# A change to a kernel

A Trainium2 kernel in Tile. Each change is traced through the code before it is run; then its result is given, and at the end why.

## The inputs

From the reference program:

~~~python
D_MODEL = 1024
BATCH = 1
SEQ = 2048
DEPTH = 1
N_META = 16
BLOCK = 128
PAD = BLOCK - N_META
HEAD_DIM = 64
SB_HEADS = 8
SB_WIDTH = SB_HEADS * HEAD_DIM
SWA_Q_HEADS = 16
SWA_KV_HEADS = 2
SWA_GROUP = SWA_Q_HEADS // SWA_KV_HEADS
SWA_WIDTH = SWA_Q_HEADS * HEAD_DIM
SWA_KV_WIDTH = SWA_KV_HEADS * HEAD_DIM
WINDOW = 128
ROPE_THETA = 10000.0
RMS_EPS = 1e-6
SPLITS = (SB_WIDTH, SB_WIDTH, SB_WIDTH, SWA_WIDTH, SWA_KV_WIDTH, SWA_KV_WIDTH, SB_WIDTH, SWA_WIDTH, D_MODEL, D_MODEL)
IN_COLS = sum(SPLITS)
kernel_name = "hybrid_stickbreak_swa_sink_gated"
_drawn_inputs = setup_inputs
def setup_inputs(seed: int = 0) -> dict:
    key = jax.random.key(seed)
    ks = jax.random.split(key, 10)
    f32 = jnp.float32
    x = jax.random.normal(ks[0], (BATCH, SEQ, D_MODEL), f32)
    meta_tokens = jax.random.normal(ks[1], (N_META, D_MODEL), f32)
    norm_gain = 1.0 + 0.02 * jax.random.normal(ks[2], (DEPTH, D_MODEL), f32)
    w_in = jax.random.normal(ks[3], (DEPTH, D_MODEL, IN_COLS), f32) * D_MODEL ** -0.5
    w_branch_sb = jax.random.normal(ks[4], (DEPTH, SB_WIDTH, D_MODEL), f32) * SB_WIDTH ** -0.5
    w_branch_swa = jax.random.normal(ks[5], (DEPTH, SWA_WIDTH, D_MODEL), f32) * SWA_WIDTH ** -0.5
    w_out = jax.random.normal(ks[6], (DEPTH, D_MODEL, D_MODEL), f32) * D_MODEL ** -0.5
    attn_sinks = jax.random.normal(ks[7], (DEPTH, SWA_Q_HEADS), f32)
    final_norm_gain = 1.0 + 0.02 * jax.random.normal(ks[8], (D_MODEL,), f32)
    return {"x": x, "meta_tokens": meta_tokens, "norm_gain": norm_gain, "w_in": w_in,
            "w_branch_sb": w_branch_sb, "w_branch_swa": w_branch_swa, "w_out": w_out,
            "attn_sinks": attn_sinks, "final_norm_gain": final_norm_gain}
def setup_inputs(seed=0):
    import zlib
    import numpy as np
    out = dict(_drawn_inputs(seed))
    spreads = {}
    factors = {'meta_tokens': 4.942, 'norm_gain': 8.0, 'attn_sinks': 8.0, 'final_norm_gain': 3.0}
    for name, (base, spread) in spreads.items():
        noise = np.random.default_rng([zlib.crc32(name.encode()), seed]).standard_normal(out[name].shape)
        drawn = base * np.exp(spread * noise) if base else spread * noise
        out[name] = __import__('jax').numpy.asarray(drawn.astype(out[name].dtype))
    for name, factor in factors.items():
        out[name] = (out[name] * factor).astype(out[name].dtype)
    return out
~~~

## The kernel

This version passes the check below. Parts that the changes do not touch are left out, as marked.

~~~python
from contextlib import ExitStack
import concourse.bass as bass
import concourse.tile as tile
from concourse import mybir
from concourse._compat import with_exitstack
F32 = mybir.dt.float32
F32R = mybir.dt.float32r
I32 = mybir.dt.int32
AF = mybir.ActivationFunctionType
ALU = mybir.AluOpType
AX = mybir.AxisListType
PSUM = bass.MemoryType.PSUM
DRAM = bass.MemoryType.DRAM
P = 128
D = 1024
KT = D // P
SEQ = 2048
NM = 16
GT = 512
RW = GT + NM
NB = SEQ // P
EPS = 1e-6
# ... lines 23 to 30 left out
AB = 6
QW = 6.0
SB = 4
FAST = 16
IDLE = 13
PLAIN = 2
FIRST = (2.0, 3.0)
C_SBQ, C_SBK, C_SBV, C_SWQ, C_SWK, C_SWV, C_SBZ, C_SWZ, C_GSB, C_GSW = (
    0, 512, 1024, 1536, 2560, 2688, 2816, 3328, 4352, 5376)
def f32(ap):
    return ap.bitcast(F32)
@with_exitstack
def tile_kernel(ctx, tc, x, xt, meta, metat, gain, w_in, w_sb, w_sw, w_out, sinks, fgain,
                cost, sint, ident_c, sel_c, out):
    nc = tc.nc
    V, A, G, T = nc.vector, nc.scalar, nc.gpsimd, nc.tensor
    def DMA(dst, src):
        return nc.sync.dma_start(*(t.bitcast(F32) if t.dtype == F32R else t for t in (dst, src)))
    ctx.enter_context(tc.manual_schedule(engines={mybir.EngineType.PE}))
    cp = ctx.enter_context(tc.tile_pool(name="const", bufs=1, side="left"))
    dp = ctx.enter_context(tc.tile_pool(name="dram", bufs=1, space=DRAM))
    pp = ctx.enter_context(tc.tile_pool(name="ps", bufs=1, space=PSUM))
    def ps(tag):
        return pp.tile([P, 512], F32, tag=tag, name="ps_" + tag, bufs={"g": 2, "z": 2, "t": 2, "o": 2}[tag])
# ... lines 55 to 61 left out
    cp.tile([P, 88], F32, name="pad")
# ... lines 63 to 67 left out
    vm = cp.tile([P, 4, 2, P], F32R, name="vm")
    wm = [cp.tile([P, GT], F32R, name=f"wm{i}") for i in range(2)]
# ... lines 70 to 76 left out
    def dram(name, shape, dt=F32):
        return dp.tile(shape, dt, tag=name, name=name)
# ... lines 79 to 102 left out
    def evac_split(h, l, acc, scale=1.0):
        A.activation(h, acc, AF.Copy, scale=scale)
        V.scalar_tensor_tensor(l, acc, scale, f32(h), op0=ALU.mult, op1=ALU.subtract)
    def rsqrt(r, ssq, pool, mid=lambda: None, t=None):
        V.tensor_scalar(ssq, ssq, 1.0 / D, EPS, op0=ALU.mult, op1=ALU.add)
        A.activation(r, ssq, AF.Ln)
        A.activation(r, r, AF.Exp, scale=-0.5)
# ... lines 110 to 112 left out
        V.tensor_tensor(t, r, r, op=ALU.mult)
        V.tensor_tensor(t, t, ssq, op=ALU.mult)
        V.tensor_scalar(t, t, -0.5, 1.5, op0=ALU.mult, op1=ALU.add)
        V.tensor_tensor(r, r, t, op=ALU.mult)
    clock = [0.0]
    def weave(main, side, ratio, credit=0.0):
# ... lines 119 to 140 left out
        for _ in chain(*gens):
            pass
    wp = ctx.enter_context(tc.tile_pool(name="w", bufs=1, side="right"))
# ... lines 144 to 146 left out
        raw = wp.tile([P, KT, P], F32, tag="raw", name="raw", bufs=2)[:, :w.shape[2], :]
# ... lines 148 to 153 left out
        wh, wl = (wp.tile([P, KT, P], F32R, tag=t, name=t, bufs=3)[:, :n, :] for t in ("wh", "wl"))
        key = w.name, c0
        if key in kept:
# ... lines 157 to 159 left out
        raw = load(c0, w) if raw is None else raw
# ... lines 161 to 184 left out
        V.tensor_tensor(a, a, b, op=ALU.mult)
        h, l = ring(), ring()
        A.copy(h, a)
        V.tensor_tensor(l, a, f32(h), op=ALU.subtract)
# ... lines 189 to 194 left out
        V.tensor_tensor(t, h, l, op=ALU.mult)
        h, l = h.bitcast(F32R), l.bitcast(F32R)
        A.copy(h, t)
        V.tensor_tensor(l, t, f32(h), op=ALU.subtract)
# ... lines 199 to 201 left out
        V.tensor_tensor(l, t, f32(h), op=ALU.subtract)
    def slots(tiles):
        it = iter(tiles)
        return lambda: next(it)
    def columns(t):
        return t.rearrange("p a b c -> p (a b c)")
# ... lines 208 to 212 left out
        for name, kk, g in (("b11", k, ga), ("b21", k + HK, ga), ("t1", k, gb), ("b22", k + HK, gb)):
# ... lines 214 to 216 left out
        b11, b21, b12, b22 = (stg() for _ in names)
# ... lines 218 to 223 left out
        t3 = free()
        V.tensor_tensor(t3, b22, b12, op=ALU.subtract)
        V.tensor_tensor(b12, b12, b11, op=ALU.subtract)
        part_split(*blk["t1", k], b12)
        part_split(*blk["b22", k], b22)
        V.tensor_tensor(b22, b22, b12, op=ALU.subtract)
        V.tensor_tensor(b21, b21, b22, op=ALU.subtract)
# ... lines 231 to 239 left out
        w = [wp.tile([P, KT, P], F32R, tag=t, name=t, bufs=3) for t in ("wh", "wl")]
        parts = [[t[:, i * HK:(i + 1) * HK] for t in w] for i in range(2)]
        for (h, l), src in zip(parts, srcs):
            A.copy(h, src)
        for (h, l), src in zip(parts, srcs):
# ... lines 245 to 253 left out
        V.tensor_tensor(r, low[0], low[1], op=ALU.add)
        V.tensor_tensor(q, r, one[0], op=ALU.subtract)
        yield
        w = fill(r, q)
        V.tensor_tensor(q, one[1], q, op=ALU.subtract)
        V.tensor_tensor(r, one[0], low[0], op=ALU.subtract)
# ... lines 260 to 263 left out
        V.tensor_tensor(r, low2[0], low2[1], op=ALU.add)
        V.tensor_tensor(q, r, two[0], op=ALU.subtract)
        yield
        w = fill(r, low[1])
        V.tensor_tensor(r, two[1], q, op=ALU.subtract)
        yield w
        w = fill(q, r)
        V.tensor_tensor(q, two[0], low2[0], op=ALU.subtract)
        yield w
        yield fill(q, low2[1])
    def branch_by_pairs(groups, blk, ahead, part, bank, new, gate_of, before, during, early):
        ga, gb = groups
        n, m = iter(range(14)), iter(range(14))
        def product(acc, w, name, start=False, stop=False):
            wh, wl = w
            for k in range(HK):
                h, l = blk[name, k]
                T.matmul(acc, lhsT=wh[:, k, :], rhs=h, start=start and k == 0, stop=False, skip_group_check=True)
                T.matmul(acc, lhsT=wh[:, k, :], rhs=l, start=False, stop=False, skip_group_check=True)
                T.matmul(acc, lhsT=wl[:, k, :], rhs=h, start=False, stop=stop and k == HK - 1, skip_group_check=True)
# ... lines 284 to 291 left out
        def close(d, z, w):
            gt = gate_of(d, ga)
            product(z, w, "t4", stop=True)
            t = part[d, ga] = new(d, ga)
            V.tensor_tensor(t, z, gt, op=ALU.mult)
# ... lines 297 to 301 left out
        rest = lambda: None
        for c in (0, 4):
# ... lines 304 to 345 left out
            if early:
                product(zb, ahead[0][0], "t2")
                keep(b, gb, zb)
            close(a + 1, za, w[1])
            w = step()
            if not early:
                product(zb, w[0], "t2")
                keep(b, gb, zb)
            middle()
            product(x, w[1], "b22", stop=True)
            gated_sum(b, gb, x)
            w = step()
            product(zb, w[0], "t3")
            gated_sum(b + 1, gb, zb)
# ... lines 360 to 366 stand in the diff
        def bank():
            return ps("gzt"[next(banks) % 3])
        def ringr(dt=F32R):
            return cp.tile([P, GT], dt, tag="R", name="ringr", bufs=29)
        def small(tag, bufs):
            return cp.tile([P, GT], F32, tag=tag, name=tag, bufs=bufs)
        for tag, shape, n in (("ssq", [P, 2, 2], 4), ("rs", [P, 2], 4), ("nwt", [P, 4], 2)):
            for _ in range(n):
                cp.tile(shape, F32, tag=tag, name=tag, bufs=n)
        fg = cp.tile([P, D], F32, name="fg")
# ... lines 377 to 389 left out
        def raw_tile():
            return cp.tile([P, D], F32, tag="xr", name="res", bufs=3)
# ... lines 392 to 397 left out
        def next_half(ga, gb):
# ... lines 399 to 475 left out
            raws = [quarters(load(d * P, w_sw)) for d in (0, 2)]
# ... lines 477 to 496 left out
            low.extend(squarish(small("a", AB)) for _ in range(2))
            for i, t in enumerate(low):
                DMA(t, w_sw[1][:, i * HK:(i + 1) * HK])
            yield
            next(gen[0])
            yield
            with tc.issue_after(last_x[0]):
                for name in ("t2", "b22"):
                    for k in range(HK):
                        fetch((name, k), ringr)
            yield
            late_splits(*(("t2", k) for k in range(HK)))
# ... lines 509 to 514 stand in the diff
        for half, groups in enumerate(halves):
            part, merged, wo = {}, {}, {}
# ... lines 517 to 523 stand in the diff
                if later is None:
                    low_part()
                else:
                    later.append(low_part)
            osb = {}
            ga, gb = groups
            gates = [(d + c, g) for c in (0, 4) for d, g in
                     ((0, ga), (2, ga), (0, gb), (1, gb), (1, ga), (2, gb), (3, gb), (3, ga))]
            loaded_gates = []
            def more_gates(n):
                while len(loaded_gates) < n and gates:
                    d, g = gates.pop(0)
                    gt = small("gt", 3)
                    DMA(gt, gw[d][g])
                    loaded_gates.append(((d, g), gt))
            def gate_of(d, g):
                more_gates(3)
                key, gt = loaded_gates.pop(0)
# ... lines 542 to 611 left out
            first_of, after = [], []
            second = [None]
            def during(n):
# ... lines 615 to 618 left out
                if n in (1, 2, 3):
                    keys = sorted(away)
                    if half:
                        keys = [(t, k) for t in ("t3", "t4") for k in range(HK)]
                    a, b = ((0, 3, 5, 7), (0, 2, 4, 8))[half][n - 1:n + 1]
                    late_splits(*keys[a:b])
                elif n in (4, 5, 6, 7 + half):
                    other_branch((4, 5, 6, 7 + half).index(n), groups[0], ringr)
                elif n in (9, 11, 12, 13):
                    other_branch((9, 11, 12, 13).index(n), groups[1], ringl)
            in_r = {(d, ga) for d in ((0, 2, 3, 4, 6), (0, 2, 3))[half]} | {(2, gb)}
            new = lambda d, g: (ringr if (d, g) in in_r else ringl)(F32)
            if half == 0:
                hand.enter_context(tc.manual_schedule(engines={mybir.EngineType.Activation, mybir.EngineType.DVE}))
            rest = [branch_by_pairs(groups, blk, ahead, part, bank, new, gate_of, before, during, half == 1)]
# ... lines 634 to 643 stand in the diff
                project(acc, ws_of[d], [osb[k, g] for k in range(4)])
                for f in rest:
                    f()
                rest = []
                gt = small("gt", 3)
                loaded[0] = DMA(gt, gs[d][g]).ins
# ... lines 650 to 666 stand in the diff
                    pair = cp.tile([P, 2, 2], F32, tag="ssq", name="ssq2", bufs=4)
                    def normed(*ts, g=g, t0=t0, pair=pair, res=res):
                        a = ts[0] - t0
                        sums = pair[:, a:a + len(ts), 0]
                        V.tensor_tensor(sums, sums, pair[:, a:a + len(ts), 1], op=ALU.add)
                        rs = cp.tile([P, 2], F32, tag="rs", name="rs2", bufs=4)[:, :len(ts)]
                        rsqrt(rs, sums, cp)
                        for n, t in enumerate(ts):
                            row = g * GT + t * P
                            for ch in range(2):
# ... lines 677 to 684 stand in the diff
                        cs = slice(ch * GT, (ch + 1) * GT)
                        row = g * GT + t * P
                        if ch == 0:
# ... lines 688 to 751 stand in the diff
    xh, xl = {}, {}
    for tag, shape, n in (("ssq", [P, 2, 4], 3), ("rs", [P, 4], 2), ("rs8", [P, 8], 1), ("nwt", [P, 4], 2)):
        for _ in range(n):
            tp.tile(shape, F32, tag=tag, name=tag, bufs=n)
    def tmp(dt=F32, rows=P):
        return tp.tile([rows, GT], dt, tag="tmp", name="tmp", bufs=9)
    def ring_x(dt=F32):
        return tp.tile([P, GT], dt, tag="xs", name="xs", bufs=XS)
    def sums():
        return tp.tile([P, 2, 4], F32, tag="ssq", name="ssq", bufs=3)
    def squares(src, rows, n):
        ssq = sums()
# ... lines 764 to 769 left out
    def scales(ssq, rows, n, tag="rs", mid=lambda: None):
        V.tensor_tensor(ssq[:rows, 0, :n], ssq[:rows, 0, :n], ssq[:rows, 1, :n], op=ALU.add)
        rs = tp.tile([P, 4], F32, tag=tag, name="rs", bufs=2)
# ... lines 773 to 775 left out
        acc = ps("t")
# ... lines 777 to 779 left out
    def scale_rows(rs, rb=None):
# ... lines 781 to 784 left out
    def x_tiles(key, n):
        xh[key] = xp.tile([P, KT, GT], F32R, tag=f"xh{n}", name="xh")
        xl[key] = xp.tile([P, KT, GT], F32R, tag=f"xl{n}", name="xl")
# ... lines 788 to 803 left out
        rows = spread(rs, NM, 1)
        V.tensor_tensor(t, t, gn.unsqueeze(2).to_broadcast([P, KT, NM]), op=ALU.mult)
        V.tensor_tensor(t, t, rows.unsqueeze(1).to_broadcast([P, KT, NM]), op=ALU.mult)
# ... lines 807 to 809 left out
    def gemm(acc, w, g, more=False, low_last=False):
        wh, wl = w
# ... lines 812 to 829 left out
    def meta_cols(ms, bank="o"):
# ... lines 831 to 833 left out
    def col_tile(w, g, use, first=False, bank="g", mbank="o"):
        acc = ps(bank)
# ... lines 836 to 881 left out
        V.tensor_tensor(lv, mv, f32(hv), op=ALU.subtract)
    pending, soon, late = [], [], []
    def flush(queue):
        todo = queue[:]
# ... lines 886 to 946 left out
    def tiles_by_tile(makes, groups, meta=False, bank="g"):
# ... lines 948 to 960 left out
    waiting = []
# ... lines 962 to 969 left out
        kk = sp.tile([P, 4, 9 * P], F32R, name="kk")
# ... lines 971 to 1210 left out
            r = bp.tile([P, RW], F32, tag="row", name="row", bufs=12)
# ... lines 1212 to 1234 left out
            wh = bp.tile([P, GT], F32R, tag="wh", name="wth", bufs=3)
            wl = bp.tile([P, GT], F32R, tag="wl", name="wtl", bufs=3)
# ... lines 1237 to 1294 left out
    HK = KT // 2
# ... lines 1296 to 1302 left out
        V.tensor_tensor(t, h0, h1, op=ALU.subtract)
        V.tensor_tensor(e, l0, l1, op=ALU.subtract)
        V.tensor_tensor(t, t, e, op=ALU.add)
# ... lines 1306 to 1310 left out
        t2, t3, t4 = [tuple(pool.tile([P, HK, GT], F32R, tag=f"{n}{s}", name=f"{n}{s}") for s in "hl")
                      for n in ("t2", "t3", "t4")]
        t1 = (xh[gb], xl[gb])
# ... lines 1314 to 1337 left out
    def combined_anew(ga, gb, rs, pool, short):
        ts = [tuple(pool.tile([P, HK, GT], F32R, tag=f"{n}{s}", name=f"{n}{s}") for s in "hl")
              for n in ("t1", "t2", "t3", "t4")]
        put_by = []
        def steps():
# ... lines 1343 to 1348 left out
            for k in range(KT):
                one = normal(gb, k, bs[k], rb)
                next(one)
                drain(last)
# ... lines 1353 to 1355 left out
            drain(last)
# ... lines 1357 to 1389 left out
    def pair_weights(c, d, pool, out, begin=False):
        raws, whole = [], []
# ... lines 1392 to 1395 left out
        a11, a12, a21, a22 = (r[:, j:j + HK, :] for r in raws for j in (0, HK))
        r1, r2, r3, r4 = (tmp().rearrange("p (k c) -> p k c", k=HK) for _ in range(4))
        s2, s1, s3, s4 = ([pool.tile([P, HK, P], F32R, tag="s" + i, name="s" + i, bufs=SB) for i in "hl"] for _ in range(4))
        V.tensor_tensor(r1, a21, a22, op=ALU.add)
        V.tensor_tensor(r2, r1, a11, op=ALU.subtract)
# ... lines 1401 to 1403 left out
        V.tensor_tensor(r3, a11, a21, op=ALU.subtract)
# ... lines 1405 to 1408 left out
        V.tensor_tensor(r4, a12, r2, op=ALU.subtract)
# ... lines 1410 to 1417 left out
        out.extend([(h1[:, :HK, :], l1[:, :HK, :]), (h1[:, HK:, :], l1[:, HK:, :]), (h2[:, HK:, :], l2[:, HK:, :]),
                    s1, s2, s3, s4])
    def sums_ahead(gs_, rs, short):
        ssqs = [sums() for _ in gs_]
        todo = [(g, ssq, i, f) for g, ssq in zip(gs_, ssqs) for i in range(4) for f in range(2)]
        while todo:
            for g, ssq, i, f in todo[:4]:
                t = ring_x()
                DMA(t, x[g * GT + i * P:g * GT + (i + 1) * P, f * GT:(f + 1) * GT])
                A.activation(t, t, AF.Square, accum_out=ssq[:, f, i:i + 1])
            del todo[:4]
            yield
        t, u = (short()[:, :8] for _ in range(2))
# ... lines 1431 to 1436 stand in the diff
        b22 = xh[gb][:, HK:, :], xl[gb][:, HK:, :]
        banks = iter(range(1 << 30))
        def product(a, b):
            acc = ps("gzt"[next(banks) % 3])
            (wh, wl), (h, l) = a, b
            for k in range(HK):
                T.matmul(acc, lhsT=wh[:, k, :], rhs=h[:, k, :], start=k == 0, stop=False)
                T.matmul(acc, lhsT=wh[:, k, :], rhs=l[:, k, :], start=False, stop=False)
                T.matmul(acc, lhsT=wl[:, k, :], rhs=h[:, k, :], start=False, stop=k == HK - 1)
            return acc
        def add(t, acc, u):
            V.tensor_tensor(t, acc, u, op=ALU.add)
        def gate_out(dst, t, silu):
# ... lines 1450 to 1456 left out
        for n, ((_, cdst, csilu), (_, ddst, dsilu)) in enumerate(pairs):
            a11, a12, a22, s1, s2, s3, s4 = nxt
            end = n + 1 == len(pairs)
            if n and not end:
                nxt = []
                drain(pair_weights(pairs[n + 1][0][0], pairs[n + 1][1][0], pool, nxt))
# ... lines 1463 to 1467 left out
            if not n:
                nxt = []
                ordered()
                drain(pair_weights(pairs[1][0][0], pairs[1][1][0], pool, nxt))
# ... lines 1472 to 1491 left out
    halves = ([2, 3], [0, 1])
    g0, g1 = halves[0]
    hand = ExitStack()
    hand.enter_context(tc.manual_schedule(engines={mybir.EngineType.DVE}))
    queue = ExitStack()
    queue.enter_context(tc.manual_schedule(engines={mybir.EngineType.SP}))
    with (tc.tile_pool(name="start", bufs=1, side="left") as bp,
          tc.manual_schedule(engines={mybir.EngineType.Activation})):
        hsplit[0] = vsplit[0] = True
        raws, accs, ms = [], {}, [None] * 3
# ... lines 1502 to 1511 left out
        def square(t, ssq, i, f=0):
            A.activation(t, t, AF.Square, accum_out=ssq[:, f, i:i + 1])
        def products(g, n, tag):
            accs[g, n] = ps(tag)
            drain(gemm(accs[g, n], ts[n][0], ("u", g), low_last=(g, n) == (g0, 0)))
# ... lines 1517 to 1544 left out
        raw = wp.tile([P, KT, P], F32, tag="raw", name="raw", bufs=2)
        raws.extend(bp.tile([P, GT], F32, tag="raw0", name="raw0", bufs=KT) for k in range(KT))
# ... lines 1547 to 1550 left out
        ts = [sbt[0]()]
# ... lines 1552 to 1574 left out
        rs = scales(ssq0, P, 4)
# ... lines 1576 to 1583 left out
        todo = blocks(g1)
# ... lines 1585 to 1616 left out
        raw = load(C_SWQ)
        pair = wp.tile([P, KT, P], F32, tag="raw", name="raw", bufs=2).rearrange("p k c -> p (k c)")
# ... lines 1619 to 1639 left out
    held = pending[:]
    del pending[:]
    for half, groups in enumerate(halves):
        gts = [lambda spec=spec: gate(*spec) for spec in specs[half]]
        if half == 1:
            with tc.tile_pool(name="fast1", bufs=1, side="left") as bp:
                byhand, hand = ExitStack(), ExitStack()
# ... lines 1647 to 1649 left out
                ts = [mk() for mk in sbt[:3]]
                *sums_x, late_lows, side = combined_anew(*groups, rs1, bp, short)
                pairs = list(zip(swz[::2], swz[1::2]))
                nxt = []
                first_pair = pair_weights(pairs[0][0][0], pairs[0][1][0], bp, nxt, True)
                side = chain(mixed(side, first_pair, (6, 7, 9)), first_pair)
                next(side)
                ts.append(gts.pop(0)())
                many = iter((1, 2, 1, 2, 2, 2, 1, 2))
                banks = iter("gzgzgzgz")
                for tiles in (ts[:3], ts[3:]):
                    for g in groups:
                        for w, use, _ in tiles:
                            drain(lagged(col_tile(w, g, use, bank=next(banks))))
                            for _ in range(next(many)):
                                next(side, None)
                drain(side)
                def rest():
                    for h, l, t in late_lows:
# ... lines 1669 to 1675 stand in the diff
            begun = []
            few = 2 if m else 3
            vsplit[0] = True
            sw_k, sw_v, sw_q, attend, ending, sel = window(half, groups, sp)
            if m:
                late_consts(sel)
                for j, t in put_off:
                    DMA(j, t)
                put_off = None
                queue.close()
            q = [[lambda p=p: sw_q(p) for p in (2 * s, 2 * s + 1)] for s in range(4)]
            steps = [(s, g) for s in range(4) for g in groups]
            if m:
                (wk, use_k, _), (wv, use_v, _), (wq, use_q, _) = sw_k(), sw_v(), sw_q(0)
                hold[0] = True
                drain(col_tile(wk, g0, use_k), col_tile(wv, g0, use_v), col_tile(wq, g0, use_q, bank="z"))
# ... lines 1692 to 1708 left out
            else:
                for mk, gs_ in ((sw_k, groups), (sw_v, groups), *((f, groups[:1]) for f in q[0])):
                    w, use, _ = mk()
                    for g in gs_:
                        drain(lagged(col_tile(w, g, use, bank=("g", "z")[len(begun) % 2])))
# ... lines 1714 to 1721 left out
            drain(side)
# ... lines 1723 to 1728 left out
        with tc.tile_pool(name=f"sb{half}", bufs=1, side="left") as bp:
# ... lines 1730 to 1739 left out
            drain(side)
        if half == 0:
            with tc.tile_pool(name="fast", bufs=1, side="left") as bp:
# ... lines 1743 to 1746 left out
                with tc.manual_schedule(engines={mybir.EngineType.Activation}):
# ... lines 1748 to 1760 left out
                    drain(sums_x[4])
# ... lines 1762 to 1767 left out
        else:
            ringl = rings()
            blk, away = {}, {}
            def pieces():
                made = [ringl(F32) for _ in range(43)]
                ring = slots([*(t.bitcast(F32R) for t in made[4:]), wm[0], wm[1], columns(vm[:, 0:2])])
# ... lines 1774 to 1778 left out
                for k in range(HK):
# ... lines 1780 to 1785 left out
                    if k == 3:
                        raws = [quarters(load(d * P, w_sw)) for d in (0, 2)]
# ... lines 1788 to 1796 left out
            blocks, ahead = [], []
            side = pieces()
            byhand = ExitStack()
            byhand.enter_context(tc.manual_schedule(engines={mybir.EngineType.Activation, mybir.EngineType.DVE}))
            next(side)
            made_w = [gts[rest]()]
            for mk in (*gts[rest + 1:], None):
                if mk:
                    made_w.append(mk())
                w, use, _ = made_w.pop(0)
                for g in groups:
                    drain(lagged(col_tile(w, g, use)))
                    next(side)
# ... lines 1810 to 1816 stand in the diff
    import numpy as np
    import concourse.bacc as bacc
    from concourse.bass_utils import run_bass_kernel_spmd
    a = {k: np.asarray(v) for k, v in inputs.items()}
    half = 32
    inv = np.power(10000.0, (-np.arange(half, dtype=np.float32) / np.float32(half)).astype(np.float64)).astype(np.float32)
    pos = np.arange(SEQ + NM - 1, -1, -1, dtype=np.float32)
    ang = (pos[None, :] * inv[:, None]).astype(np.float64)
    sin = np.sin(ang).astype(np.float32)
# ... lines 1826 to 1854 left out
~~~

## The check

Each version is built for the chip and then run in the instruction-level simulator with its race detector on. The run must end, and the outputs must be finite and agree with the reference within bounds. A version can fail by a data race, a semaphore race, a deadlock, NaN or inf, wrong values, a read of memory that it has not written, or a refusal by the build. The simulator fills memory that was never written with NaN and refuses most reads of bytes that still belong to an earlier tile. Tile gives a tile its slot at its first write; tiles of one tag take their slots in the order in which the code first writes them, while other ready work may be reordered; a deadlock over slots is found when the kernel is built.

## Change 1, to the kernel above

~~~diff
--- before.py
+++ after.py
@@ -360,7 +360,7 @@
             middle()
             rest = lambda d=b + 1, z=zb, w=w[1]: close(d, z, w)
         return rest
-    def finish(ringl, blk, away, blocks, ahead):
+    def finish(ringl, blk, away, blocks, ahead, out_sums):
         cp = cst.enter_context(tc.tile_pool(name="wb", bufs=1, side="right"))
         banks = iter(range(1 << 30))
         loaded = [None]
@@ -509,6 +509,214 @@
             late_splits(*(("b22", k) for k in range(2)))
             yield
             yield
+        def by_quads(ga, gb, raws, a11, a12, a22, b11, b21, res, gone):
+            places = {}
+            def lend(*tiles):
+                return iter([t for pair in tiles for t in pair])
+            def fetched(name, it, src):
+                places[name] = [(next(it), next(it)) for _ in range(HK)]
+                for (h, l), s in zip(places[name], src):
+                    DMA(f32(l), s)
+            def own(name, it):
+                places[name] = [(next(it), next(it)) for _ in range(HK)]
+            def weight_sums(name):
+                return [out_sums[name, k] for k in range(HK)]
+            c11, c12, c21, c22 = ([raws[d, g] for d in ds] for ds, g in (
+                (range(HK), ga), (range(HK, KT), ga), (range(HK), gb), (range(HK, KT), gb)))
+            osb_tiles, extra = lend(*gone), []
+            for tag in ("wh", "wl"):
+                for _ in range(3):
+                    u = columns2(wp.tile([P, KT, P], F32R, tag=tag, name=tag, bufs=3))
+                    extra.extend((u[:, :GT], u[:, GT:]))
+            extra = iter(extra)
+            own("s1", osb_tiles)
+            fetched("t1", osb_tiles, weight_sums("t1"))
+            own("s2", extra)
+            def summed(dst, a, b, op, key=None):
+                def f():
+                    V.tensor_tensor(dst, a, b, op=op)
+                    if key:
+                        name, k = key
+                        A.copy(places[name][k][0], dst)
+                return f
+            def low_of(name, k, src, copies=None):
+                def f():
+                    h, l = places[name][k]
+                    V.tensor_tensor(l, src, f32(h), op=ALU.subtract)
+                    if copies:
+                        high(copies, k)
+                return f
+            def high(name, k):
+                h, l = places[name][k]
+                A.copy(h, f32(l))
+            def low_there(name, k, copies=None):
+                def f():
+                    h, l = places[name][k]
+                    V.tensor_tensor(l, f32(l), f32(h), op=ALU.subtract)
+                    if copies:
+                        high(copies, k)
+                return f
+            def both(f, g):
+                def h():
+                    f()
+                    g()
+                return h
+            ks = range(HK)
+            todo = [summed(c22[k], c21[k], c22[k], ALU.add, ("s1", k)) for k in ks]
+            todo += [low_of("s1", k, c22[k], "t1") for k in ks]
+            todo += [summed(c21[k], c11[k], c21[k], ALU.subtract) for k in ks]
+            todo += [low_there("t1", k) for k in ks]
+            todo += [summed(c11[k], c22[k], c11[k], ALU.subtract, ("s2", k)) for k in ks]
+            todo += [low_of("s2", k, c11[k], "t2") for k in ks]
+            todo += [low_there("t2", k) for k in ks]
+            todo += [summed(c12[k], c12[k], c11[k], ALU.subtract, ("s4", k)) for k in ks]
+            todo += [both(low_of("s4", k, c12[k]), lambda k=k: A.copy(places["b22"][k][0], c22[k])) for k in ks]
+            todo += [low_of("b22", k, c22[k]) for k in ks]
+            def s3_high(k):
+                A.copy(places["s3"][k][0], c21[k])
+            def s3_low(k):
+                def f():
+                    if k == 0:
+                        for j in ks:
+                            s3_high(j)
+                    low_of("s3", k, c21[k], "t3")()
+                return f
+            todo += [s3_low(k) for k in ks]
+            todo += [low_there("t3", k, "t4") for k in ks]
+            todo += [low_there("t4", k) for k in ks]
+            def work(n=3):
+                for f in todo[:n]:
+                    f()
+                del todo[:n]
+            zs_ = [ps("o"), ps("t"), ps("o"), ps("t")]
+            xs_ = [ps("g"), ps("z"), ps("g"), ps("z")]
+            def product(acc, a, b, t, start=False, stop=False, c=slice(0, GT)):
+                ts = slice(t * P, (t + 1) * P)
+                for k in range(HK):
+                    (ah, al), (bh, bl) = a[k], b[k]
+                    T.matmul(acc[:, c], lhsT=ah[:, ts], rhs=bh[:, c], start=start and k == 0, stop=False, skip_group_check=True)
+                    T.matmul(acc[:, c], lhsT=ah[:, ts], rhs=bl[:, c], start=False, stop=False, skip_group_check=True)
+                    T.matmul(acc[:, c], lhsT=al[:, ts], rhs=bh[:, c], start=False, stop=stop and k == HK - 1, skip_group_check=True)
+            def add(g, t, ch, acc):
+                r = res[g, t][ch]
+                V.tensor_tensor(r, acc, r, op=ALU.add)
+                return r
+            ssq = {}
+            def square(g, t, ch, acc):
+                if (g, t) not in ssq:
+                    pair = cp.tile([P, 2, 2], F32, tag="ssq", name="ssq2", bufs=4)
+                    for i in range(2):
+                        ssq[g, t + i] = pair[:, i]
+                A.activation(acc, res[g, t][ch], AF.Square, accum_out=ssq[g, t][:, ch:ch + 1])
+            def norm(g, t):
+                sq = ssq[g, t]
+                q = cp.tile([P, 2], F32, tag="rs", name="rs2", bufs=4)
+                r, u = q[:, :1], q[:, 1:]
+                V.tensor_tensor(sq[:, :1], sq[:, :1], sq[:, 1:], op=ALU.add)
+                V.tensor_scalar(sq[:, :1], sq[:, :1], 1.0 / D, EPS, op0=ALU.mult, op1=ALU.add)
+                A.activation(r, sq[:, :1], AF.Ln)
+                A.activation(r, r, AF.Exp, scale=-0.5)
+                yield
+                V.scalar_tensor_tensor(u, r, r, sq[:, :1], op0=ALU.mult, op1=ALU.mult)
+                V.tensor_scalar(u, u, -0.5, 1.5, op0=ALU.mult, op1=ALU.add)
+                V.tensor_tensor(r, r, u, op=ALU.mult)
+                for ch in range(2):
+                    c = res[g, t][ch]
+                    V.scalar_tensor_tensor(c, c, r, fg[:, ch * GT:(ch + 1) * GT], op0=ALU.mult, op1=ALU.mult)
+                    row = g * GT + t * P
+                    DMA(out[row:row + P, ch * GT:(ch + 1) * GT], c)
+                yield
+            rows = range(4)
+            for t in rows:
+                product(xs_[t], a12, b21, t, True, True)
+                add(ga, t, 0, xs_[t])
+                work()
+            again = lend(*a12, *b21)
+            fetched("t2", again, weight_sums("t2"))
+            own("b22", again)
+            for t in rows:
+                product(zs_[t], a11, b11, t, True)
+                add(ga, t, 0, zs_[t])
+                work()
+            for t in rows:
+                square(ga, t, 0, xs_[t])
+            again = lend(*a11, *b11)
+            own("s4", again)
+            for k in ks:
+                DMA(c22[k], w_out[0, (k + HK) * P:(k + HK + 1) * P, GT:])
+            fetched("t3", again, weight_sums("t3"))
+            for t in rows:
+                product(xs_[t], places["s1"], places["t1"], t, True)
+                add(gb, t, 1, xs_[t])
+                work()
+            own("s3", lend(*places["s1"]))
+            fetched("t4", lend(*places["t1"]), weight_sums("t4"))
+            for t in rows:
+                product(zs_[t], places["s2"], places["t2"], t)
+                add(ga, t, 1, zs_[t])
+                work()
+            for t in rows:
+                product(xs_[t], places["s4"], places["b22"], t, stop=True)
+                add(ga, t, 1, xs_[t])
+                square(ga, t, 1, xs_[t])
+                work()
+            lag = []
+            for t in rows:
+                product(zs_[t], places["s3"], places["t3"], t)
+                add(gb, t, 1, zs_[t])
+                square(gb, t, 1, xs_[t])
+                work()
+                for n in lag:
+                    next(n)
+                lag = [norm(ga, t)]
+                next(lag[0])
+            t = 3
+            rf = small("gt", 3), small("gt", 3)
+            u = cp.tile([P, 2], F32, tag="rs", name="rs2", bufs=4)
+            s0, s2 = u[:, :1], u[:, 1:]
+            V.tensor_scalar(s0, ssq[gb, t][:, 1:], 1.0 / D, EPS, op0=ALU.mult, op1=ALU.add)
+            V.tensor_tensor(rf[1], res[gb, t][1], fg[:, GT:], op=ALU.mult)
+            for t in rows[:3]:
+                product(zs_[t], a22, places["t4"], t, stop=True)
+                add(gb, t, 0, zs_[t])
+                square(gb, t, 0, zs_[t])
+                for n in lag:
+                    next(n)
+                lag = [norm(gb, t)]
+                next(lag[0])
+            t = 3
+            sum_of = ssq[gb, t][:, :1]
+            for i, c in enumerate((slice(0, GT // 2), slice(GT // 2, GT))):
+                product(zs_[t], a22, places["t4"], t, stop=True, c=c)
+                r = res[gb, t][0][:, c]
+                V.tensor_tensor(r, zs_[t][:, c], r, op=ALU.add)
+                if i == 0:
+                    A.activation(zs_[t][:, c], r, AF.Square, accum_out=sum_of)
+                V.tensor_tensor(rf[0][:, c], r, fg[:, c], op=ALU.mult)
+                if i == 0:
+                    for n in lag:
+                        next(n)
+                    V.tensor_scalar(s2, sum_of, 1.0 / D, s0, op0=ALU.mult, op1=ALU.add)
+                    s0 = s2
+                    sum_of = cp.tile([P, 2, 2], F32, tag="ssq", name="ssq2", bufs=4)[:, 0, :1]
+                else:
+                    A.activation(zs_[t][:, c], r, AF.Square, accum_out=sum_of)
+            row = gb * GT + t * P
+            q = cp.tile([P, 2], F32, tag="rs", name="rs2", bufs=4)
+            rs, u = q[:, :1], q[:, 1:]
+            A.activation(rs, sum_of, AF.Ln, bias=s0, scale=1.0 / D)
+            A.activation(rs, rs, AF.Exp, scale=-0.5)
+            V.tensor_scalar(u, sum_of, 1.0 / D, s0, op0=ALU.mult, op1=ALU.add)
+            V.scalar_tensor_tensor(u, rs, rs, u, op0=ALU.mult, op1=ALU.mult)
+            V.tensor_scalar(u, u, -0.5, 1.5, op0=ALU.mult, op1=ALU.add)
+            a, b = rf[1], rf[0]
+            A.activation(a, a, AF.Copy, scale=rs)
+            V.tensor_scalar(b, b, rs, u, op0=ALU.mult, op1=ALU.mult)
+            DMA(out[row:row + P, :GT], b)
+            A.activation(a, a, AF.Copy, scale=u)
+            A.dma_start(out[row:row + P, GT:], a)
+        def columns2(t):
+            return t.rearrange("p k c -> p (k c)")
         gen = [blocks]
         outputs_left, last_x = [], [None]
         hand = ExitStack()
@@ -517,7 +725,7 @@
             def out_weights(k, ch, later=None):
                 raw = small("a", AB)
                 loaded[0] = DMA(raw, w_out[0, k * P:(k + 1) * P, ch * GT:(ch + 1) * GT]).ins
-                ring = ringl if k < ((0, 2), (1, 3))[half][ch] else ringr
+                ring = fresh if half else ringl if k < (0, 2)[ch] else ringr
                 h, l = wo[k, ch] = ring(), ring()
                 A.copy(h, raw)
                 low_part = lambda: V.tensor_tensor(l, raw, f32(h), op=ALU.subtract)
@@ -634,10 +842,19 @@
             before(14)
             if half == 0:
                 DMA(fg, fgain.to_broadcast([P, D]))
-            for d in range(2):
-                out_weights(d, 0)
-            ws_of = {}
-            for d, g in [(d, g) for ds in ([0, 1], *([d] for d in range(2, 8))) for g in groups for d in ds]:
+            if half:
+                names = "t2", "b22", "t3", "t4"
+                first = [columns(vm[:, 2:4]), columns(vm[:, 0:2]), wm[1], wm[0]]
+                dead = iter([*(t for name in names for k in range(HK) for t in blk[name, k]), *(ringl() for _ in range(4))])
+                fresh = lambda: next(dead)
+                order, turn = (0, 4, 1, 5, 2, 6, 3, 7), [(4 + j) % 8 for j in range(8)]
+            else:
+                order = turn = range(8)
+            turn = iter(turn)
+            for _ in range(2):
+                out_weights(next(turn), 0)
+            ws_of, raws, res = {}, {}, {}
+            for d, g in [(d, g) for ds in (order[:2], *([d] for d in order[2:])) for g in groups for d in ds]:
                 if d not in ws_of:
                     ws_of[d] = weights(d * P, w_sb)
                 acc = bank()
@@ -650,17 +867,46 @@
                 V.tensor_tensor(gt, acc, gt, op=ALU.mult)
                 t = part[d, g]
                 V.tensor_tensor(t, gt, t, op=ALU.add)
-                mh, ml = merged[d, g] = ringl(), ringl()
-                A.copy(mh, t)
+                raws[d, g] = t
+                lows = []
+                if not half or g == ga or d >= HK:
+                    ring = fresh if half else ringl
+                    if half and g == ga and d < 2:
+                        ring = first.pop
+                    mh, ml = merged[d, g] = ring(), ring()
+                    A.copy(mh, t)
+                    lows.append(lambda ml=ml, t=t, mh=mh: V.tensor_tensor(ml, t, f32(mh), op=ALU.subtract))
                 for f in after:
                     f()
-                after[:] = [lambda ml=ml, t=t, mh=mh: V.tensor_tensor(ml, t, f32(mh), op=ALU.subtract)]
-                if g == groups[1] and d < 6:
-                    out_weights(d + 2, 0, after)
+                after[:] = lows
+                k = next(turn, None) if g == gb else None
+                if k is not None:
+                    out_weights(k, 0, after)
+                if half and (d, g) == (6, ga):
+                    for i in range(4):
+                        row = ga * GT + i * P
+                        u = raw_tile() if i < 3 else columns2(wp.tile([P, KT, P], F32, tag="raw", name="raw", bufs=2))
+                        DMA(u, x[row:row + P, :])
+                        res[ga, i] = u[:, :GT], u[:, GT:]
             for f in after:
                 f()
             del after[:]
-            side = next_half(*halves[1]) if half == 0 else iter(())
+            if half:
+                u = columns2(wp.tile([P, KT, P], F32, tag="raw", name="raw", bufs=2))
+                res[gb, 0] = u[:, :GT], u[:, GT:]
+                for i in range(1, 4):
+                    res[gb, i] = small("a", AB), small("a", AB)
+                for i in range(4):
+                    row = gb * GT + i * P
+                    for ch in (1, 0):
+                        DMA(res[gb, i][ch], x[row:row + P, ch * GT:(ch + 1) * GT])
+                by_quads(ga, gb, raws, *([merged[d, g] for d in ds] for ds, g in (
+                    (range(HK), ga), (range(HK, KT), ga), (range(HK, KT), gb))),
+                    [wo[k, 0] for k in range(HK)], [wo[k, 0] for k in range(HK, KT)], res,
+                    [osb[k, g] for g in groups for k in range(4)])
+                hand.close()
+                return
+            side = next_half(*halves[1])
             for g in groups:
                 for t0 in range(0, 4, 2):
                     res, ssq, scaled_by = {}, {}, {}
@@ -677,8 +923,7 @@
                                 cs = slice(ch * GT, (ch + 1) * GT)
                                 V.scalar_tensor_tensor(res[t][:, cs], res[t][:, cs], rs[:, n:n + 1], fg[:, cs], op0=ALU.mult, op1=ALU.mult)
                             DMA(out[row:row + P, :], res[t])
-                    end = (half, g, t0) == (1, groups[1], 2)
-                    final = (half, g, t0) == (0, groups[1], 2)
+                    final = (g, t0) == (groups[1], 2)
                     paired = (g, t0) in ((groups[0], 0), (groups[1], 2))
                     order = [(n, t) for n in range(2) for t in (t0, t0 + 1)]
                     for ch, t in order if paired else sorted(order, key=lambda o: o[1]):
@@ -688,64 +933,31 @@
                             res[t] = cp.tile([P, D], F32, tag="xr", name="res", bufs=3)
                             last_x[0] = DMA(res[t], x[row:row + P, :]).ins
                         ts = slice(t * P, (t + 1) * P)
-                        last = end and t == 3
                         if ch == 0:
                             ssq[t] = pair[:, t - t0]
-                        sum_of = ssq[t][:, ch:ch + 1]
-                        if last:
-                            rf = scaled_by[ch] = small("a", AB)
-                        for i, c in enumerate((slice(0, GT // 2), slice(GT // 2, GT)) if last and ch else (slice(0, GT),)):
-                            acc = bank()[:, :c.stop - c.start]
-                            for k in range(KT):
-                                (mh, ml), (wh, wl) = merged[k, g], wo[k, ch]
-                                T.matmul(acc, lhsT=mh[:, ts], rhs=wh[:, c], start=k == 0, stop=False)
-                                T.matmul(acc, lhsT=mh[:, ts], rhs=wl[:, c], start=False, stop=False)
-                                T.matmul(acc, lhsT=ml[:, ts], rhs=wh[:, c], start=False, stop=k == KT - 1)
-                            r = res[t][:, cs][:, c]
-                            V.tensor_tensor(r, acc, r, op=ALU.add)
-                            if last:
-                                V.tensor_tensor(rf[:, c], r, fg[:, cs][:, c], op=ALU.mult)
-                            if i:
-                                s2 = cp.tile([P, 1], F32, tag="rs", name="rs2", bufs=4)
-                                V.tensor_scalar(s2, sum_of, 1.0 / D, s0, op0=ALU.mult, op1=ALU.add)
-                                s0, sum_of = s2, cp.tile([P, 2], F32, tag="ssq", name="ssq2", bufs=4)[:, 0:1]
-                            A.activation(acc, r, AF.Square, accum_out=sum_of)
+                        acc = bank()
+                        for k in range(KT):
+                            (mh, ml), (wh, wl) = merged[k, g], wo[k, ch]
+                            T.matmul(acc, lhsT=mh[:, ts], rhs=wh, start=k == 0, stop=False)
+                            T.matmul(acc, lhsT=mh[:, ts], rhs=wl, start=False, stop=False)
+                            T.matmul(acc, lhsT=ml[:, ts], rhs=wh, start=False, stop=k == KT - 1)
+                        r = res[t][:, cs]
+                        V.tensor_tensor(r, acc, r, op=ALU.add)
+                        A.activation(acc, r, AF.Square, accum_out=ssq[t][:, ch:ch + 1])
                         if (g, t, ch) == (groups[0], 0, 0):
                             for k in range(KT):
                                 out_weights(k, 1)
-                        if (end or final) and ch and t == t0:
+                        if final and ch and t == t0:
                             normed(t)
                         if not ch or t == t0 or final or not paired:
                             next(side, None)
                         if ch and not paired:
                             normed(t)
-                        if last:
-                            if ch == 0:
-                                s0 = cp.tile([P, 1], F32, tag="rs", name="rs2", bufs=4)
-                                V.tensor_scalar(s0, ssq[t][:, 0:1], 1.0 / D, EPS, op0=ALU.mult, op1=ALU.add)
-                    if half and (g, t0) == (groups[0], 0):
-                        hand.close()
                     if final:
                         outputs_left.append(lambda f=normed, t=t0: f(t + 1))
-                    elif not end and paired:
+                    elif paired:
                         normed(t0, t0 + 1)
                         next(side, None)
-                    for t in (t0, t0 + 1):
-                        row = g * GT + t * P
-                        if end and t == 3:
-                            s1 = sum_of
-                            rs, u = (cp.tile([P, 1], F32, tag="rs", name="rs2", bufs=4) for _ in range(2))
-                            A.activation(rs, s1, AF.Ln, bias=s0, scale=1.0 / D)
-                            A.activation(rs, rs, AF.Exp, scale=-0.5)
-                            V.tensor_scalar(u, s1, 1.0 / D, s0, op0=ALU.mult, op1=ALU.add)
-                            V.scalar_tensor_tensor(u, rs, rs, u, op0=ALU.mult, op1=ALU.mult)
-                            V.tensor_scalar(u, u, -0.5, 1.5, op0=ALU.mult, op1=ALU.add)
-                            a, b = scaled_by[0], scaled_by[1]
-                            A.activation(a, a, AF.Copy, scale=rs)
-                            V.tensor_scalar(b, b, rs, u, op0=ALU.mult, op1=ALU.mult)
-                            DMA(out[row:row + P, GT:], b)
-                            A.activation(a, a, AF.Copy, scale=u)
-                            A.dma_start(out[row:row + P, :GT], a)
     fst = ExitStack()
     xp = fst.enter_context(tc.tile_pool(name="x", bufs=1, side="right"))
     tp = fst.enter_context(tc.tile_pool(name="tmp", bufs=1, side="right"))
@@ -1431,6 +1643,20 @@
         for n, ssq in enumerate(ssqs):
             V.tensor_tensor(t[:, 4 * n:4 * n + 4], ssq[:, 0], ssq[:, 1], op=ALU.add)
         rsqrt(rs, t, tp, t=u)
+    out_sums = {}
+    def output_weight_sums():
+        for k in range(HK):
+            b11, b12, b22, b21 = (ring_x() for _ in range(4))
+            for t, (kk, ch) in ((b11, (k, 0)), (b12, (k, 1)), (b22, (k + HK, 1)), (b21, (k + HK, 0))):
+                DMA(t, w_out[0, kk * P:(kk + 1) * P, ch * GT:(ch + 1) * GT])
+            V.tensor_tensor(b11, b12, b11, op=ALU.subtract)
+            V.tensor_tensor(b12, b22, b12, op=ALU.subtract)
+            V.tensor_tensor(b22, b22, b11, op=ALU.subtract)
+            V.tensor_tensor(b21, b21, b22, op=ALU.subtract)
+            for name, t in (("t1", b11), ("t2", b22), ("t3", b12), ("t4", b21)):
+                out_sums[name, k] = dram(f"o{name}{k}", [P, GT])
+                DMA(out_sums[name, k], t)
+            yield
     def gate_pairs(ga, gb, pairs, pool, sums_x, nxt, ordered, along, between):
         t1, t2, t3, t4 = sums_x[:4]
         b11, b21 = ((xh[ga][:, j:j + HK, :], xl[ga][:, j:j + HK, :]) for j in (0, HK))
@@ -1669,7 +1895,7 @@
                         V.tensor_tensor(l, t, f32(h), op=ALU.subtract)
                     byhand.close()
                 hand.close()
-                gate_pairs(*groups, pairs, bp, sums_x, nxt, rest, iter(()), lambda: None)
+                gate_pairs(*groups, pairs, bp, sums_x, nxt, rest, output_weight_sums(), lambda: None)
             mid.close()
         with tc.tile_pool(name=f"swa{half}", bufs=1, side="left") as sp:
             m = half == 0
@@ -1810,7 +2036,7 @@
             A.preload_act_table_set("natural_log_exp_and_others")
             byhand.close()
     fst.close()
-    finish(ringl, blk, away, blocks[0], ahead)
+    finish(ringl, blk, away, blocks[0], ahead, out_sums)
     cst.close()
 _OUT = (2048, 1024)
 def kernel(**inputs):
~~~

### Trace

1. Hunks in order.
 - `finish` gains `out_sums`.
 - `by_quads` and `columns2` are new: 8 PSUM banks (o, t, g, z, two each), tags wh/wl, ssq, rs, gt.
 - `out_weights` uses `fresh` in half 1.
 - The merge loop gets a new order, `dead`, `first`, `raws`, and `res` in tags xr, raw and a.
 - The half-1 output loop and its special tail are removed.
 - `output_weight_sums` writes 16 DRAM tiles through `ring_x`.
 - The call sites pass `output_weight_sums()` and `out_sums`.

2. Is the algebra right? In `output_weight_sums`, b11 becomes B12-B11 = T1, b12 becomes B22-B12 = T3, b22 becomes B22-T1 = T2, and b21 becomes B21-T2. The stored names t1, t2, t3, t4 are b11, b22, b12, b21, which matches. In `by_quads`, c22 = A21+A22 = S1, c21 = A11-A21 = S3, c11 = S1-A11 = S2, c12 = A12-S2 = S4.
 - `zs_` holds A11·B11, then adds S2·T2, S3·T3, and A22·(B21-T2).
 - `xs_` holds A12·B21, restarts with S1·T1, then adds S4·B22.
 - ga ch0 gets A12B21 + A11B11. ga ch1 gets A11B11+S2T2 and S1T1+S4B22. gb ch1 gets S1T1 and A11B11+S2T2+S3T3. gb ch0 gets that sum plus A22(B21-T2).
 These are the four Winograd blocks, and T4's reversed sign agrees with the addition.

3. Does `todo` run ahead of its data? It holds 13 groups of 4, 52 entries, three per `work()`, 12 per loop.
 - Loop 1: entries 0-11, S1, its lows with t1 highs, S3.
 - Loop 2: 12-23, t1 lows, S2, s2 lows with t2 highs. `fetched("t2", again, ...)` stands before it.
 - Loop 3: 24-35, t2 lows, S4, s4 lows with b22 highs. `DMA(c22[k], w_out...)` stands before it, and the last use of S1 in c22 was at 16-19.
 - Loop 4: 36-47, b22 lows, s3, t3 lows with t4 highs. s3 and t4 get places just before, after the loop that consumed s1 and t1.
 - Loop 5: 48-51, t4 lows.
 Products read t1 in loop 3, s2/t2 in loop 4, s4/b22 in loop 5, s3/t3 in loop 6 and t4 last; each low is emitted a loop earlier or more.

4. Are lent places enough? `gone` is 8 osb pairs, 16 tiles: s1 takes 8, t1 takes 8. a12 plus b21 give 16 for t2 and b22; a11 plus b11 give 16 for s4 and t3. s1's eight serve s3, t1's eight serve t4. `extra` has 12 halves and s2 takes 8. Every low is rewritten as F32R by V before a matmul reads it; highs come from `A.copy`.

5. Does `dead` run out? It holds 4 names × 4 × 2 = 32, plus 4 `ringl()`, 36. Uses: output weights 8×2 = 16; merged ga 8×2 minus the four from `first` = 12; merged gb with d >= 4, 8. The total is 36. `first.pop` serves d = 0 (wm[0], wm[1]) and d = 1 (vm halves); vm[:, 0:2] flattens to 2·2·128 = 512 columns. `rest` still runs a "t4" product after the first `project`; the early `fresh` calls hand out t2, and t4 comes later in the iterator.

6. Can `wm`/`vm[:, 0:2]` also be inside half 1's blk, giving one memory twice? The printed `next_half` fetches t2 and b22 with `ringr`; the t3/t4 lines are left out. `pieces`, which uses wm and vm, fills the earlier half. No printed line shows an overlap.

7. Ring occupancy: ringr has 29: t2 and b22 16, parts 4 by `in_r`, group 0's osb 8 if each piece is a pair, total 28. On ringl: 12 parts, 8 osb, t3/t4 16 if held there, 4 new, 40. Its size is left out, but `pieces` makes 43. No excess shows.

8. Slots of the small tags, since V and A are by hand until `hand.close()`.
 - a: six residual tiles of AB = 6; weight raws finish at the flush of `after`.
 - xr: three. raw: `res[ga,3]` is taken at (6, ga), and `res[gb,0]` follows. No slot waits on a later use.
 - gt: two of 3.
 - ssq: two ga pairs and two gb pairs, then a fifth. norm(ga,3) finishes at the first trip of `for t in rows[:3]`, so its pair is free.
 - rs: one held `u`, one lagging norm, one new; at most three of 4.
 Each `norm` has two yields and exactly two `next` calls; norm(gb,2) ends inside the last i == 0 trip.

9. PSUM: do squares destroy a partial sum? `square(ga, t, 0, xs_[t])` follows the read of xs, and the next product there has start=True. `square(ga,t,1,...)` and `square(gb,t,1,...)` come after xs is finished. zs is squared into only after the A22 product. In the last tile, ScalarE writes columns 0-255 before PE continues on 256-511. The Trainium skill's PSUM page says such writes neither set nor clear the written bits, and the second half has start False on columns whose bits P1 set. Same-bank accesses across engines are ordered by tile tracking.

10. Tail: s0 = ch1 sum/D + EPS, s2 adds the first half of ch0, and `Ln` takes the second half's sum with bias s0. rf[1] goes to columns GT: and rf[0] to :GT, both right.

11. Half 0: `turn` gives 0, 1, then 2 to 7 at gb for d = 0 to 5, as before. `fresh` is bound before half 1's printed `out_weights` calls.

12. Are out_sums all made? `gate_pairs` steps `along` in left-out lines; four steps are needed. It formerly accepted an empty iterator. Four xs tiles per step match what `sums_ahead` already takes; XS and other live xs tiles are not shown. The DRAM tiles are written by DMA and read under the same key, a tracked dependence.

13. Weighing: no printed line gives a fault. The riskiest access is the reuse of c22 for B22, closed by its DMA standing after loop 2, which ends S1's use. Residual risk sits in left-out lines: `along`, rings, and blk places. The forecast is that it passes.

Verdict before the run: it passes the check (chance of passing: 78 in 100).

### Result

The version passed the check.

## Why change 1 passed

A near version deadlocked:

~~~text
DeadlockException: Deadlock detected!
Tile ssq2_22820 (needed by I-22821, InstActivation from kernel.py::603) is waiting for a slot of tag 'ssq' of pool 'wb' (bufs=4); all of that tag's slots are held by ssq2_22583, ssq2_22585, ssq2_22587, ssq2_22589.
If the tiles on a line above must be live at the same time, raise bufs= for their tag or give some of them another tag.
  line 2066, in kernel: with tile.TileContext(nc, schedule_with_timeline_sim=True) as tc:
~~~

From that version to this one (the hunks that bear on the fault; 8 others are left out):

~~~diff
--- before.py
+++ after.py
@@ -600,5 +605,7 @@
             def square(g, t, ch, acc):
                 if (g, t) not in ssq:
-                    ssq[g, t] = cp.tile([P, 2, 2], F32, tag="ssq", name="ssq2", bufs=4)[:, 0]
+                    pair = cp.tile([P, 2, 2], F32, tag="ssq", name="ssq2", bufs=4)
+                    for i in range(2):
+                        ssq[g, t + i] = pair[:, i]
                 A.activation(acc, res[g, t][ch], AF.Square, accum_out=ssq[g, t][:, ch:ch + 1])
             def norm(g, t):
~~~

The place where the near version broke is tag "ssq" with bufs=4. Activation and DVE stay hand-scheduled until `hand.close()`, so program order is fixed there. `square(ga, t, 0, ...)` opens ga's sums, and `norm(ga, t)` is their last reader. In the S3·T3 loop `square(gb, t, 1, ...)` stands before `norm(ga, t)`.

In the near version `square` made one tile per (g, t). The four ga tiles filled all four slots; `square(gb, 0, 1)` needed a fifth. The first slot could come free only after `norm(ga, 0)`, whose `Ln` stands later on the same Activation order. That matches the message: four ssq2 tiles hold the tag and an InstActivation waits. That they are ga's four follows from the code; the message does not name them.

Here `for i in range(2): ssq[g, t + i] = pair[:, i]` puts two rows in one [P, 2, 2] tile: two tiles for ga, two for gb, four in all. The fifth, for the last half row's `sum_of`, is first written in the i == 1 trip, after every ga norm. The message gives the first half of the deciding rule, that a waiting tile needs a slot and all are held; that the holders' last readers stand behind the waiter follows from the code.

On a chip. No chip run of this version is shown, and a pass in the simulator leaves that open.

The trace in hindsight. Step 8 decided it: "two ga pairs and two gb pairs, then a fifth", with ga's norms ended before the fifth. One count is loose, though its bound of three holds: step 8's "one held `u`, one lagging norm, one new". `next(n)` ends the lagging norm before the next `norm` makes its tile, so two are live; the four slots still suffice. The other counts recompute: 52 entries, 36 dead tiles, 28 ringr tiles if osb pieces are pairs. Step 13 ranked the c22 reuse as riskiest, whereas the near version broke at ssq. Steps 6, 7 and 12 rested on left-out lines; the pass settles, for the simulator, the wm/vm overlap, the ring sizes and the four steps of `along`.

To carry over. When accumulators are kept alive across a deferred norm on hand-ordered engines, count the tag's live tiles at each first write against bufs, and check that the reader freeing a slot is not issued after the write that needs it.
